# A change to a kernel

A Trainium2 kernel in raw Bass. Each change is traced through the code before it is run; then its result is given, and at the end why.

## The inputs

From the reference program:

~~~python
D_MODEL = 1024
BATCH = 1
SEQ = 256
DEPTH = 2
N_EVEN = (DEPTH + 1) // 2
N_ODD = DEPTH // 2
D_PLE = 256
D_FF = 2816
EPS = 1e-6
N_NORMS = 5
NEG_BIG = -1e30
F_MIN = 1e-6
LB_MAX = 0.999
A_HEADS = 8
A_HEAD_DIM = 64
A_WIDTH = A_HEADS * A_HEAD_DIM
A_CHUNK = 128
B_HEADS = 4
B_KEY_DIM = 128
B_VAL_DIM = 128
B_KW = B_HEADS * B_KEY_DIM
B_VW = B_HEADS * B_VAL_DIM
B_CHUNK = 64
EVEN_IN = 2 * A_WIDTH + 2 * B_KW + 2 * B_VW
EVEN_OUT = A_WIDTH + B_VW
C_HEADS = 8
C_NOPE = 128
C_ROPE = 64
C_V = 128
C_QK = C_NOPE + C_ROPE
Q_LORA = 384
KV_LORA = 256
ODD_IN = Q_LORA + KV_LORA + C_ROPE
ATTN_BLOCK = 128
ROPE_THETA = 10000.0
ATTN_SCALE = C_QK ** -0.5
DEPTH_2 = 1
ATTN_HEADS = 6
ATTN_HEAD_DIM = 64
ATTN_WIDTH = ATTN_HEADS * ATTN_HEAD_DIM
MOBA_BLOCK = 256
MOBA_TOPK = 3
MOBA_QUERY_CHUNK = 64
SSD_HEADS = 6
SSD_HEAD_DIM = 64
SSD_WIDTH = SSD_HEADS * SSD_HEAD_DIM
SSD_GROUPS = 2
SSD_STATE = 128
SSD_CONV = 4
SSD_CHUNK = 128
XBC_WIDTH = SSD_WIDTH + 2 * SSD_GROUPS * SSD_STATE
def setup_inputs(seed=0):
    out = dict(first_inputs(seed))
    for name, value in second_inputs(seed + 1).items():
        if name != "x":
            out[name + "_2"] = value
    return out
def setup_inputs(seed=0):
    import zlib
    import numpy as np
    out = dict(_drawn_inputs(seed))
    spreads = {}
    factors = {'gmlp_v_norm': 8.0,
     'gmlp_b_s': 8.0,
     'hgrn_out_norm': 8.0,
     'mla_q_a_norm': 8.0,
     'mla_kv_a_norm': 8.0,
     'mla_q_norm': 8.0,
     'mla_k_norm': 8.0,
     'conv_b_2': 7.12,
     'd_skip_2': 23.657,
     'ssd_norm_2': 15.111,
     'norm_ffn_2': 2.918,
     'norm_mix_2': 3.086,
     'dt_bias_2': 2.812,
     'a_log_2': 3.428,
     'pool_scale_2': 8.0}
    for name, (base, spread) in spreads.items():
        noise = np.random.default_rng([zlib.crc32(name.encode()), seed]).standard_normal(out[name].shape)
        drawn = base * np.exp(spread * noise) if base else spread * noise
        out[name] = __import__('jax').numpy.asarray(drawn.astype(out[name].dtype))
    for name, factor in factors.items():
        out[name] = (out[name] * factor).astype(out[name].dtype)
    return out
~~~

## The kernel

This version passes the check below. Parts that the changes do not touch are left out, as marked.

~~~python
import math
from contextlib import ExitStack
import concourse.bass as bass
from concourse import mybir
class Steps:
    def __init__(self, sem, names, calls=1):
        self.sem, self.names, self.calls, self.said = sem, names, calls, 0
    def after(self, name, call=0):
        return call * len(self.names) + self.names.index(name) + 1
    def done(self, instruction, name, call=0):
        self.said += 1
        assert self.said == self.after(name, call), (name, self.names[(self.said - 1) % len(self.names)])
        instruction.then_inc(self.sem, 1)
def build_block(nc, io, out):
# ... lines 15 to 20 left out
    FF = io["ffn_w_gate"].shape[3]
    HC = 256
    NCH = FF // HC
# ... lines 24 to 27 left out
    FFN_SLOTS = 3 * NCH
# ... lines 29 to 48 left out
    with ExitStack() as stack:
# ... lines 50 to 109 left out
        first_low = sem("first_low")
        high_ready = sem("high_ready")
        split_ready = sem("split_ready")
        weights_used = sem("weights_used")
        x_loaded = sem("x_loaded")
        params_loaded = sem("params_loaded")
        gains_rows_loaded = sem("gains_rows_loaded")
        rows_loaded = sem("rows_loaded")
        ident_ready = sem("ident_ready")
        consts_ready = sem("consts_ready")
        cols_turned = sem("cols_turned")
        cols_ready = sem("cols_ready")
        x_ready = sem("x_ready")
        half_ready = sem("half_ready")
        r_steps = sem("r_steps")
        sq_ready = sem("sq_ready")
        rstd_ready = sem("rstd_ready")
        rows_ready = sem("rows_ready")
        turned = sem("turned")
        cols_high = sem("cols_high")
        cols_low = sem("cols_low")
        pair_high = sem("pair_high")
        column_high = sem("column_high")
        pair_low = sem("pair_low")
        silu_ready = sem("silu_ready")
        prod_ready = sem("prod_ready")
        prod_turned = sem("prod_turned")
        blocks_ready = sem("blocks_ready")
        blocks_out = sem("blocks_out")
        blocks_moved = sem("blocks_moved")
        prod_high = sem("prod_high")
        prod_low = sem("prod_low")
        gain_loaded = sem("gain_loaded")
        stored = sem("stored")
        lb_steps = sem("lb_steps")
        sum_loaded = [sem(f"sum_loaded{j}") for j in range(2)]
        sum_ready, sum_high, sum_low = sem("sum_ready"), sem("sum_high"), sem("sum_low")
        last_sum_ready = sem("last_sum_ready")
        sums_used = sem("sums_used")
        mix_diag, mix_row, mix_ready = sem("mix_diag"), sem("mix_row"), sem("mix_ready")
        mix_taken, mix_high, mix_low = sem("mix_taken"), sem("mix_high"), sem("mix_low")
        evicted, combined = sem("evicted"), sem("combined")
        act_chain, dve_chain, pool_chain = sem("act_chain"), sem("dve_chain"), sem("pool_chain")
        class Chain:
            def __init__(self, s):
                self.sem, self.n = s, 0
            def __call__(self, eng, instruction):
                self.n += 1
                instruction.then_inc(self.sem, 1)
                eng.wait_ge(self.sem, self.n)
        act_link, dve_link, pool_link = Chain(act_chain), Chain(dve_chain), Chain(pool_chain)
        def load_slot(sp, n, pieces):
            if n >= RING:
                sp.wait_ge(split_ready, n - RING + 1)
            assert len(pieces) == 2
            for dst, src in pieces:
                sp.dma_start(dst, src).then_inc(raw_loaded[n % RING], 16)
        def loads_through(n):
            return len([m for m in range(n % RING, n + 1, RING) if m not in summed])
        def raw_view(n, k, w):
            return raw[:, n % RING, 0:k * w].rearrange("p (k n) -> p k n", k=k)
        width = [SLOT] * total
        for s, name in enumerate(PLAN):
            if name == "mla":
                width[base[s] + 2] = 8 * 192
                for j in (3, 6, 7, 8):
                    width[base[s] + j] = 3 * 384
            if name == "hybrid":
# ... lines 178 to 184 stand in the diff
                ORDER += [("b11", c), ("b21", c), ("b22", c), ("d", waiting.pop(0)), ("sum", c)]
                waiting, c = waiting + [c + 1, c], c + 2
            else:
                ORDER += [("a", c), ("b", c)]
                if len(waiting) > 1:
                    ORDER.append(("d", waiting.pop(0)))
                waiting, c = waiting + [c], c + 1
        LAST_DOWN = [ORDER[-1][1]] + waiting
        ORDER += [("d", w) for w in waiting]
        assert len(ORDER) == FFN_SLOTS
        PLACE = {what: i for i, what in enumerate(ORDER)}
        TURN = [c for kind, c in ORDER if kind == "d"]
        summed = [base[s] + PLACE["sum", g] for s, name in enumerate(PLAN) if name == "ffn" for g in PAIRS]
        spare = {base[s] + u: u for s in range(1, len(PLAN)) if PLAN[s - 1] == "ple" for u in range(2)}
        def high_of(n):
            return spare_h[:, spare[n], :] if n in spare else wh[:, n % RING, :]
        def low_of(n):
            return spare_l[:, spare[n], :] if n in spare else wl[:, n % RING, :]
        def first_part(t, n, j):
            return t[:, n, j * SLOT // 2:(j + 1) * SLOT // 2]
        def split_high(act, n):
            if n < 2:
                act.wait_ge(first_loaded[n], 32)
                nc.scalar.activation(first_part(wh, n, 0), first_part(raw, n, 0), ACT.Copy).then_inc(first_high, 1)
                act.wait_ge(raw_loaded[n], 32)
                nc.scalar.activation(first_part(wh, n, 1), first_part(raw, n, 1), ACT.Copy).then_inc(high_ready, 1)
                return
            if n in summed:
                act.wait_ge(last_sum_ready, summed.index(n) + 1)
            else:
                act.wait_ge(raw_loaded[n % RING], 32 * loads_through(n))
            if n >= RING and n not in spare:
                act.wait_ge(weights_used, n - RING + 1)
            nc.scalar.activation(high_of(n)[:, 0:width[n]], raw[:, n % RING, 0:width[n]], ACT.Copy)\
              .then_inc(high_ready, 1)
        def split_low(dve, n):
            if n < 2:
                for j, (ready, done) in enumerate(((first_high, first_low), (high_ready, split_ready))):
                    dve.wait_ge(ready, n + 1)
                    nc.vector.tensor_tensor(first_part(wl, n, j), first_part(raw, n, j), first_part(wh, n, j).bitcast(f32),
                                            ALU.subtract).then_inc(done, 1)
                return
            dve.wait_ge(high_ready, n + 1)
            nc.vector.tensor_tensor(low_of(n)[:, 0:width[n]], raw[:, n % RING, 0:width[n]],
                                    high_of(n)[:, 0:width[n]].bitcast(f32), ALU.subtract)\
              .then_inc(split_ready, 1)
        class Ahead:
            def __init__(self, split):
                self.split, self.n = split, 0
            def through(self, eng, n):
                while self.n <= min(n, total - 1):
                    self.split(eng, self.n)
                    self.n += 1
            def before(self, eng, n):
                self.through(eng, n + RING - 1)
        act_ahead, dve_ahead = Ahead(split_high), Ahead(split_low)
        def take_slot(pe, n):
            pe.wait_ge(split_ready, n + 1)
        def product(o, xh, xl, a, b, first, last, onto=False):
            nc.tensor.matmul(o, xh, b, start=first, stop=False, skip_group_check=onto)
            nc.tensor.matmul(o, xh, a, start=False, stop=False, skip_group_check=onto)
            return nc.tensor.matmul(o, xl, a, start=False, stop=last, skip_group_check=onto)
        def product_high(o, xh, a, b, first):
            nc.tensor.matmul(o, xh, a, start=first, stop=False)
            nc.tensor.matmul(o, xh, b, start=False, stop=False)
        def product_low(o, xl, a, last):
            return nc.tensor.matmul(o, xl, a, start=False, stop=last)
        def high_by(pe, s, c, banks_n):
# ... lines 253 to 502 left out
        def ffn_load(sp, n, f, w_gate, w_up, w_down):
# ... lines 504 to 519 left out
            for i, (kind, c) in enumerate(ORDER):
# ... lines 521 to 539 left out
                for q, g in enumerate(PAIRS):
                    if 0 <= i - PAIR_LOADS[g] < 4:
                        sp.wait_ge(weights_used, n + 2)
                        load_far(sp, len(PAIRS) * f + q, g, *divmod(i - PAIR_LOADS[g], 2))
        PAIR_LOADS = {g: max(6, PLACE["a", g - 2]) for g in PAIRS}
        def early_low(c, k):
            return TURN.index(c) - 2 > TURN.index(k) + 1
        def gate_banks(c):
            if c == 1:
                return (2, 3)
            return (1, 2) if c - 2 in PAIRS else (0, 1)
        def far(c):
            return c - 1 in PAIRS
# ... lines 553 to 557 left out
        def product_rows(c, tt):
            if far(c):
                return (far_0, far_1)[tt]
            if c in PAIRS:
                return (bank(0), near_1)[tt]
            return bank(gate_banks(c)[tt])
        def row_scale(c, tt):
            return 1.0 if far(c) or (c in PAIRS and tt == 1) else rstd[:, tt:tt + 1]
# ... lines 566 to 575 left out
        def ffn_pe(pe, n, s, f):
# ... lines 577 to 580 left out
            def down(c, halfway=None):
                first, last, place = c == 0, c == NCH - 1, n + PLACE["d", c]
                h, l = (last_h, last_l) if last else product_home(c)
                pe.wait_ge(prod_low, f * NCH + TURN.index(c) + 1)
# ... lines 585 to 664 left out
            def plain(c, between=None):
                if c - 2 in PAIRS:
                    pe.wait_ge(combined, 5 * (len(PAIRS) * f + PAIRS.index(c - 2)) + 4)
                elif c > 1:
                    pe.wait_ge(prod_ready, f * NCH + TURN.index(0 if c == 2 else c - 1) + 1)
# ... lines 670 to 697 left out
            def pair(c):
                q = len(PAIRS) * f + PAIRS.index(c)
                near = [of_tile(v, 0, 0) for v in (hth, htl)], [of_tile(v, 0, 1) for v in (hth, htl)]
                pe.wait_ge(prod_ready, f * NCH + TURN.index(c - 1))
# ... lines 702 to 704 left out
                pe.wait_ge(prod_ready, f * NCH + TURN.index(c - 1) + 1)
# ... lines 706 to 723 left out
            while c < NCH - 1:
                if c in PAIRS:
# ... lines 726 to 735 left out
            def turn_last():
                pe.wait_ge(prod_ready, (f + 1) * NCH)
# ... lines 738 to 741 left out
            plain(NCH - 1)
# ... lines 743 to 746 left out
            down(NCH - 1)
        def ffn_act(act, n, s, f):
            def silu(c, tiles=None):
                for tt in tiles or product_tiles(c):
                    if far(c):
                        act.wait_ge(combined, 5 * pair_of(c - 1) + (4, 3)[tt])
                    elif c in PAIRS:
                        act.wait_ge(prod_ready, f * NCH + TURN.index(c))
                        if tt == 1:
                            act.wait_ge(combined, 5 * pair_of(c) + 5)
                    else:
                        act.wait_ge(weights_used, n + PLACE["b", c] + 1)
                    nc.scalar.activation(silu_g[:, tt, :], product_rows(c, tt)[:, 0:HC], ACT.Silu, scale=row_scale(c, tt)).then_inc(silu_ready, 1)
            def pair_of(c):
                return len(PAIRS) * f + PAIRS.index(c)
            def moves(c):
                return f * (NCH - 1) + TURN.index(c) + 1
# ... lines 764 to 766 left out
            def move_in(c):
                act.wait_ge(blocks_out, 16 * moves(c))
                if TURN.index(c) > 1:
                    act.wait_ge(prod_low, f * NCH + TURN.index(c) - 1)
                act.dma_start(moved_home(c).rearrange("p (q c) -> p q c", q=4),
                              bounce[TURN.index(c) % 2].rearrange("(q n) (r c) -> (n r) q c", q=4, r=4)).then_inc(blocks_moved, 16)
# ... lines 773 to 804 left out
            if s + 1 in ple_of:
                ple_fetch(act, ple_of[s + 1])
            act_ahead.through(act, n + 3)
            if s == 0:
                act.wait_ge(cols_turned, 2)
                nc.scalar.activation(cols[:, MIX2:ROWS_A], ps[:, 5, MIX2:ROWS_A], ACT.Copy).then_inc(cols_ready, 1)
                nc.scalar.activation(conv_cols[:, :], ps[:, 5, P:P + ROWS_B], ACT.Copy).then_inc(cols_ready, 1)
                act.wait_ge(lb_steps, 1)
                nc.scalar.activation(lb[:, 1, :], lb[:, 0, :], ACT.Exp).then_inc(lb_steps, 1)
            rms(act, s)
            def next_of(c):
                return TURN[TURN.index(c) + 1]
            silu(0)
            act_ahead.through(act, n + 4)
            move_out(0)
            act_ahead.through(act, n + 5)
            move_in(0)
            silu(1)
            act_ahead.through(act, n + 6)
            move_out(1)
            high(0)
            c = 2
            while c < NCH - 1:
                if c in PAIRS:
                    k = ORDER[PLACE["b22", c] + 1][1]
                    evict(c, 0)
                    through("d", k)
                    evict(c, 1)
                    move_out(c - 1)
                    through("sum", c)
                    act_ahead.through(act, n + PLACE["sum", c] + 1)
                    move_in(c - 1)
                    silu(c + 1)
                    act_ahead.through(act, n + PLACE["sum", c] + 2)
                    move_out(c + 1)
                    silu(c)
                    high(next_of(k))
                    act_ahead.through(act, n + PLACE["sum", c] + 3)
                    move_in(c + 1)
                    move_out(c)
                    if early_low(c, k):
                        high(TURN[TURN.index(c) - 2])
                    c += 2
                    continue
                k = ORDER[PLACE["b", c] + 1][1]
                act_ahead.through(act, n + PLACE["a", c] + 3)
                if c == 2:
                    move_in(1)
                silu(c)
                if c - 2 in PAIRS:
                    move_in(c - 2)
                if c + 1 in PAIRS:
                    sum_high_of(c + 1, 2, HIGH1, SUM1)
                if c > 2:
                    high(next_of(k))
                act_ahead.through(act, n + PLACE["b", c] + 3)
                if c + 1 in PAIRS:
                    sum_high_of(c + 1, 3, HIGH2, SUM3)
                else:
                    move_out(c)
                if c == 2:
                    high(1)
                act_ahead.through(act, n + PLACE["d", k] + 3)
                if c == 2:
                    mix_high_parts()
                if c + 1 not in PAIRS:
                    move_in(c)
                if c + 2 in PAIRS:
                    sum_high_of(c + 2, 1, HIGH3, SUM2)
                c += 1
            act_ahead.through(act, n + PLACE["a", c] + 3)
            if len(LAST_DOWN) < 5:
                high(LAST_DOWN[1])
            silu(c)
            for k, after in zip(LAST_DOWN, LAST_DOWN[2:-1]):
                act_ahead.through(act, n + PLACE["d", k] + 2)
                high(after)
            act_ahead.through(act, n + FFN_SLOTS)
            high_turned(1, 2, last_h)
            if s + 1 in ple_of:
                act.wait_ge(prod_low, f * NCH + NCH - 2)
                turn_act(act, s + 1, 0, 2, dst=p_high, banks=(3,))
            act_ahead.before(act, n + FFN_SLOTS - 1)
        def ffn_dve(dve, n, s, f):
            def multiply(c):
                for i, tt in enumerate(product_tiles(c)):
                    dve.wait_ge(silu_ready, TT * (f * NCH + TURN.index(c)) + i + 1)
                    m = nc.vector.scalar_tensor_tensor(out=prod[:, tt, :], in0=product_rows(c, tt)[:, HC:2 * HC], scalar=row_scale(c, tt),
                                                       in1=silu_g[:, tt, :], op0=ALU.mult, op1=ALU.mult)
                m.then_inc(prod_ready, 1)
            def turn_blocks(c):
                dve.wait_ge(prod_ready, f * NCH + TURN.index(c) + 1)
                if TURN.index(c) > 0:
                    dve.wait_ge(blocks_out, 16 * (f * (NCH - 1) + TURN.index(c)))
                nc.vector.transpose(prod_blocks.rearrange("p (r g t) -> p g r t", r=4, g=4),
                                    prod[:, :, :].rearrange("p t (k n r) -> p (t k) r n", k=2, r=4)).then_inc(blocks_ready, 1)
            def low(c):
                h, l = product_home(c)
                dve.wait_ge(prod_high, f * NCH + TURN.index(c) + 1)
                nc.vector.tensor_tensor(prod_tiles(l), moved_tiles(c), prod_tiles(h).bitcast(f32), ALU.subtract).then_inc(prod_low, 1)
            def low_turned(c, b, to, high):
                dve.wait_ge(prod_high, c + (f * NCH + 1))
                nc.vector.tensor_tensor(to[:, :, :], bank(b).rearrange("p (t k) -> p t k", t=TT),
                                        high[:, :, :].bitcast(f32), ALU.subtract).then_inc(prod_low, 1)
            def pair_of(c):
                return len(PAIRS) * f + PAIRS.index(c)
            def row_diagonals():
                rms(dve, s)
                for tt in range(TT):
                    m = nc.vector.tensor_scalar(diag[:, tt, :], ident[:, :], rstd[:, tt:tt + 1], None, ALU.mult)
                m.then_inc(mix_diag, 1)
            def turned_rows():
                dve_link(dve, nc.vector.tensor_tensor(rows_turned, hth[:, :, :].bitcast(f32), htl[:, :, :].bitcast(f32), ALU.add))
            def mix_rows():
                v = rows_turned
                dve.wait_ge(mix_row, f + 1)
                nc.vector.tensor_tensor(v, v, repeated(bank(7, T), 1, KT), ALU.mult).then_inc(mix_taken, 1)
            def mix():
                v = rows_turned
                dve.wait_ge(mix_taken, f + 1)
                a11, a12, a21, a22 = (v[:, 4 * half:4 * half + 4, tt * P:(tt + 1) * P] for tt in range(TT) for half in range(2))
                nc.vector.tensor_tensor(mixed(2), a11, a21, ALU.subtract)
                dve_link(dve, nc.vector.tensor_tensor(mixed(0), a21, a22, ALU.subtract))
                dve_link(dve, nc.vector.tensor_tensor(mixed(1), mixed(0), a11, ALU.subtract))
                nc.vector.tensor_tensor(mixed(3), mixed(1), a12, ALU.add).then_inc(mix_ready, 1)
            def mix_low_parts():
                dve.wait_ge(mix_high, f + 1)
                nc.vector.tensor_tensor(arena_r[:, MIX:MIX + 4 * 512], arena[:, MIX:MIX + 4 * 512],
                                        arena_r[:, MIX_HIGH:MIX_HIGH + 4 * 512].bitcast(f32), ALU.subtract)
                at = MIX_HIGH + 4 * 512
                nc.vector.tensor_tensor(arena_r[:, MIX + 4 * 512:MIX + 5 * 512].rearrange("p (k t) -> p k t", k=4), rows_turned[:, 4:KT, P:T],
                                        arena_r[:, at:at + 512].bitcast(f32).rearrange("p (k t) -> p k t", k=4), ALU.subtract).then_inc(mix_low, 1)
            def raw_of(kind, c):
                p = n + PLACE[kind, c]
                dve.wait_ge(raw_loaded[p % RING], 32 * loads_through(p))
                return raw[:, p % RING, :]
            def sum_of(at):
                return arena[:, at:at + SLOT]
            def far_sum(c):
                q = pair_of(c)
                for loaded in sum_loaded:
                    dve.wait_ge(loaded, 32 * (q + 1))
                dve.wait_ge(mix_low, f + 1)
                nc.vector.tensor_tensor(sum_of(SUM2), sum_of(SUM3), sum_of(SUM1), ALU.add).then_inc(sum_ready, 1)
            def near_sums(c):
# ... lines 950 to 995 left out
                dve.wait_ge(cols_ready, 3)
                nc.vector.tensor_tensor(lb[:, 0, :], cols[:, LB:LB + 4], cols[:, LB:LB + 4], ALU.subtract).then_inc(lb_steps, 1)
            multiply(0)
            row_diagonals()
            if s == 0:
                dve.wait_ge(lb_steps, 2)
                dve_link(dve, nc.vector.reciprocal(lb[:, 2, :], lb[:, 1, :]))
                dve_link(dve, nc.vector.tensor_tensor(lb[:, 2, :], lb[:, 2, :], lb[:, 1, :], ALU.mult))
                dve_link(dve, nc.vector.tensor_tensor(lb[:, 0, :], lb[:, 2, :], lb[:, 2, :], ALU.subtract))
                dve_link(dve, nc.vector.tensor_scalar(lb[:, 0, :], lb[:, 0, :], 0.0, 0.999, ALU.max, ALU.min))
                dve_link(dve, nc.vector.tensor_scalar(lb[:, 1, :], lb[:, 0, :], -1.0, 1.0, ALU.mult, ALU.add))
            def next_of(c):
                return TURN[TURN.index(c) + 1]
            turn_blocks(0)
            dve_ahead.through(dve, n + 5)
            multiply(1)
            turn_blocks(1)
            turned_rows()
            mix_rows()
            dve_ahead.through(dve, n + 6)
            low(0)
            mix()
            c = 2
            while c < NCH - 1:
                if c in PAIRS:
                    k = ORDER[PLACE["b22", c] + 1][1]
                    through("d", k)
                    combine(c, 0)
                    through("sum", c)
                    combine(c, 1)
                    combine(c, 2)
                    combine(c, 3)
                    dve_ahead.through(dve, n + PLACE["sum", c] + 1)
                    multiply(c + 1)
                    turn_blocks(c + 1)
                    combine(c, 4)
                    dve_ahead.through(dve, n + PLACE["sum", c] + 2)
                    multiply(c)
                    turn_blocks(c)
                    dve_ahead.through(dve, n + PLACE["sum", c] + 3)
                    low(next_of(k))
                    if early_low(c, k):
                        low(TURN[TURN.index(c) - 2])
                    c += 2
                    continue
                k = ORDER[PLACE["b", c] + 1][1]
                if c + 1 in PAIRS:
                    near_sums(c + 1)
                    sum_low_of(c + 1, 1, HIGH3, SUM2)
                dve_ahead.through(dve, n + PLACE["a", c] + 3)
                multiply(c)
                if c + 1 in PAIRS:
                    sum_low_of(c + 1, 2, HIGH1, SUM1)
                else:
                    turn_blocks(c)
                if c > 2:
                    low(next_of(k))
                dve_ahead.through(dve, n + PLACE["b", c] + 3)
                if c == 2:
                    low(1)
                if c + 1 in PAIRS:
                    last_sum(c + 1)
                    sum_low_of(c + 1, 3, HIGH2, SUM3)
                    turn_blocks(c)
                dve_ahead.through(dve, n + PLACE["d", k] + 3)
                if c == 2:
                    mix_low_parts()
                if c + 2 in PAIRS:
                    far_sum(c + 2)
                c += 1
            dve_ahead.through(dve, n + PLACE["a", c] + 3)
            if len(LAST_DOWN) < 5:
                low(LAST_DOWN[1])
            multiply(NCH - 1)
            for k, after in zip(LAST_DOWN, LAST_DOWN[2:-1]):
                dve_ahead.through(dve, n + PLACE["d", k] + 2)
                low(after)
            dve_ahead.through(dve, n + FFN_SLOTS)
            low_turned(NCH - 1, 2, last_l, last_h)
            if s + 1 in ple_of:
                turn_dve(dve, s + 1, 0, 2, dst=p_low, dst_h=p_high, banks=(3,))
            if s != FINAL:
                add_result(dve, s, 0.5 if f < 4 else 1.0)
        rows_turned = arena[:, SUM2:SUM2 + KT * T].rearrange("p (k t) -> p k t", k=KT)
        FFN_BANKS = (2, 3, 4, 6)
        def after_ple(s):
            return s > 0 and PLAN[s - 1:s + 1] == ["ple", "ffn"]
        last_h, last_l = hth[:, KT - 2:KT, :], htl[:, KT - 2:KT, :]
        FFN_GAIN = [GAINS, GAINS + 2 * KT, GAINS + 5 * KT, GAINS + 7 * KT, FFN2]
        fs = {s: PLAN[:s].count("ffn") for s in range(len(PLAN))}
        FINAL = len(PLAN) - 1
        final_ready = sem("final_ready")
        FIN_DVE = Steps(sem("final_dve"), ["sum0", "sum1a", "sum1b"])
        FIN_ACT = Steps(sem("final_act"), ["square0", "square1a", "square1b"])
        FIN_POOL = Steps(sem("final_pool"), ["rstd0", "rstd1"])
        final_sq = arena[:, 1536:1536 + TT * D].rearrange("p (t n) -> p t n", t=TT)
        last_sq = arena[:, 4096:4097]
        ple_gate = Steps(sem("ple_act"), ["sigmoid00", "sigmoid01", "squares00", "squares01",
                                          "sigmoid10", "sigmoid11", "squares10", "squares11"], 2)
        ple_vector = Steps(sem("ple_dve"), ["product00", "product01", "gained00", "gained01",
                                            "product10", "product11", "gained10", "gained11"], 2)
        ple_rstd = Steps(sem("ple_pool"), ["rstd0", "rstd1"], 2)
        p_loaded = sem("p_loaded")
        tile_ready = sem("tile_ready")
        p_rows = arena[:, 0:TT * HC].rearrange("p (t n) -> p t n", t=TT)
        ple_sq = arena[:, 1536:1536 + TT * D].rearrange("p (t n) -> p t n", t=TT)
        gained = arena[:, 5120:5120 + TT * D].rearrange("p (t n) -> p t n", t=TT)
        ple_ms = arena[:, 4096:4096 + 2 * TT]
        ple_warm = arena[:, 4104:4105]
        ple_rs = arena[:, 4100:4100 + TT]
        gain_row = arena[:, 512:512 + D]
        ples = {s: PLAN[:s].count("ple") for s in range(len(PLAN))}
        ple_of = {s: ples[s] for s in range(len(PLAN)) if PLAN[s] == "ple"}
        def ple_fetch(act, l):
            act.dma_start(gain_row[:, :], io["norm_gains"][l, 4:5, :].partition_broadcast(P)).then_inc(gain_loaded, 16)
            act.dma_start(p_rows, io["p"][l, 0].rearrange("(t p) n -> p t n", p=P)).then_inc(p_loaded, 16)
        def ple_load(sp, s, l):
            n = base[s]
            v = io["ple_w_proj"][l].rearrange("(k p) n -> p k n", p=P)
            load_slot(sp, n, [(raw_view(n, 2, D)[:, j:j + 1, :], v[:, j:j + 1, :]) for j in range(2)])
            load_square(sp, n + 1, io["ple_w_gate"][l])
        PLE_BANKS = (4, 6, 5, 7)
        def ple_pe(pe, s, l):
            n = base[s]
            turn_x(pe, s, 0, PLE_BANKS[0])
            turn_x(pe, s, 1, PLE_BANKS[1])
            turned_by(pe, s, 0, 1)
            take_slot(pe, n)
            for tt in range(TT):
                for kk in range(2):
                    for half in range(2):
                        c = kk * D + half * 512
                        m = product(bank(2 * tt + half), p_high[:, kk, tt * P:(tt + 1) * P], p_low[:, kk, tt * P:(tt + 1) * P],
                                    wh[:, n % RING, c:c + 512], wl[:, n % RING, c:c + 512], kk == 0, kk == 1)
                if tt == 0:
                    turn_x(pe, s, 2, PLE_BANKS[2])
                    turn_x(pe, s, 3, PLE_BANKS[3])
            m.then_inc(weights_used, 1)
            turned_by(pe, s, 1, 4)
            def gate_piece(j, kk, half, tt):
                k, at, r = 2 * j + kk, kk * D + half * 512, (n + 1 + j) % RING
                return product(bank(4 + 2 * tt + half), hth[:, k, tt * P:(tt + 1) * P], htl[:, k, tt * P:(tt + 1) * P],
                               wh[:, r, at:at + 512], wl[:, r, at:at + 512], k == 0, k == KT - 1)
            for j in range(2):
                take_slot(pe, n + 1 + j)
# ... lines 1141 to 1663 left out
        MH, NOPE, ROPE, QL, KVL = 8, 128, 64, 384, 256
# ... lines 1665 to 1668 left out
        m_q = ar(TT * MH * QK, "p (t h d) -> p t h d", t=TT, h=MH)
        m_qr = ar(TT * MH * ROPE, "p (t h d) -> p t h d", t=TT, h=MH)
        m_k = ar(TT * MH * NOPE, "p (t h d) -> p t h d", t=TT, h=MH)
        m_krot = ar(TT * MH * ROPE, "p (t h d) -> p t h d", t=TT, h=MH)
        m_v = ar(TT * MH * NOPE, "p (t h d) -> p t h d", t=TT, h=MH)
        m_qt = ar(MH * T, "p (h t) -> p h t", h=MH)
        m_kt = ar(MH * T, "p (h t) -> p h t", h=MH)
        m_qrt = ar(MH * T, "p (h t) -> p h t", h=MH)
        m_krt = ar(MH // 2 * T, "p (h t) -> p h t", h=MH // 2)
# ... lines 1678 to 1685 left out
        m_ss = ar(2 * TT * MH, "p (a t h) -> p a t h", a=2, t=TT)
        m_rs = ar(2 * TT * MH, "p (a t h) -> p a t h", a=2, t=TT)
# ... lines 1688 to 1695 left out
        m_ksq = xn[:, :, :].rearrange("p t (h d) -> p t h d", h=MH)
        ML_PE = Steps(sem("mla_pe"), ["k_turned0", "k_rope_turned0", "q_turned0", "scores0", "scores1", "q_turned1", "k_turned1",
                                      "k_rope_turned1", "turned0", "scores2", "turned1", "scores3", "output0", "q_turned2"]
                      + ["turned2", "scores4", "output1"]
                      + [v for h in range(3, MH + 1) for v in [f"turned{h}"] * (h < MH) + [f"scores{h + 2}"] * (h + 2 < MH)
                         + [f"output{h - 1}"]])
        ML_ACT = Steps(sem("mla_act"), ["sin", "c0", "c_sq_q", "c1", "c_sq_kv", "q0", "q_sq0", "k0", "k_sq0", "v0", "v1", "q1", "k_sq1",
                                        "q_sq1", "k_cols0", "q_cols0", "q2", "q_sq2", "probs0", "q_cols1", "probs1", "q3", "columns0",
                                        "k_cols1", "columns1", "probs2", "row_high0", "q_odd_cols", "q_cols2", "q_cols3", "probs3", "q_sq3"]
                       + [v for h in range(2, MH) for v in [f"columns{h}", f"row_high{h - 1}"] + [f"probs{h + 2}"] * (h + 2 < MH)]
                       + [f"row_high{MH - 1}"])
        ML_DVE = Steps(sem("mla_dve"), ["angles", "k_rotated", "q_rope0", "q_squares0", "k_squares0", "k_scaled0", "k_rope0", "k1",
# ... lines 1708 to 1711 left out
                       + [v for h in range(2, MH) for v in [f"max{h + 2}"] * (h + 2 < MH) + [f"row_low{h - 1}"]
                          + [f"scaled{h + 2}"] * (h + 2 < MH)]
                       + [f"row_low{MH - 1}"])
# ... lines 1715 to 1734 left out
        def mla_pe(pe, s):
# ... lines 1736 to 1824 left out
            def output(h):
                after_act(f"columns{h}")
                if h >= 1:
                    after_dve(f"row_low{h - 1}")
# ... lines 1829 to 1832 left out
            def out_product(h, half, tts=range(TT)):
                place = n + 9 + h // 2
                if half == 0:
                    after_dve(f"row_low{h}")
# ... lines 1837 to 1839 left out
                for tt in tts:
                    m = product(bank(4 + 2 * tt + half), hth[:, h, tt * P:(tt + 1) * P], htl[:, h, tt * P:(tt + 1) * P],
                                wh[:, place % RING, at:at + 512], wl[:, place % RING, at:at + 512], h == 0, h == MH - 1)
                if h == MH - 1 and half == 0:
# ... lines 1844 to 1868 left out
            for h in range(2, MH):
# ... lines 1870 to 1879 left out
                if h + 2 < MH:
# ... lines 1881 to 1884 left out
            output(MH - 1)
            out_product(MH - 2, 0)
            out_product(MH - 1, 0)
            out_product(MH - 2, 1)
            turn_ahead(pe, s + 1)
            out_product(MH - 1, 1)
        def mla_act(act, s):
# ... lines 1892 to 2009 left out
            for h in range(2, MH):
                columns(h)
                row_high(h - 1)
                if h + 2 < MH:
# ... lines 2014 to 2017 left out
            row_high(MH - 1)
# ... lines 2019 to 2043 left out
        def mla_dve(dve, s):
# ... lines 2045 to 2118 left out
            def maxima(h):
                if h % 2 == 0:
                    dve.wait_ge(ML_POOL.sem, ML_POOL.after(f"q_rstd{h // 2}"))
                after_pe(f"scores{h}")
                pr, sm, b = m_probs[h % 2], m_small[h % 4], S_BANKS[h % 2]
                nc.vector.scalar_tensor_tensor(out=pr[:, 0:P], in0=ps[:, b, 0:P], scalar=m_rs[:, 0, 0, h:h + 1],
                                               in1=causal[:, 0:P], op0=ALU.mult, op1=ALU.add)
                dve_link(dve, nc.vector.scalar_tensor_tensor(out=pr[:, P:3 * P], in0=ps[:, b, P:3 * P], scalar=m_rs[:, 0, 1, h:h + 1],
                                                             in1=causal[:, P:3 * P], op0=ALU.mult, op1=ALU.add))
                nc.vector.tensor_reduce(sm[:, 0:1], pr[:, 0:P], AX.X, ALU.max, negate=True)
                ML_DVE.done(nc.vector.tensor_reduce(sm[:, 1:2], pr[:, P:3 * P], AX.X, ALU.max, negate=True), f"max{h}")
            def scaled(h):
                after_act(f"probs{h}")
                pr, sm = m_probs[h % 2], m_small[h % 4]
                dve_link(dve, nc.vector.reciprocal(sm[:, 4:6], sm[:, 2:4]))
                nc.vector.tensor_scalar(pr[:, 0:P], pr[:, 0:P], sm[:, 4:5], None, ALU.mult)
                ML_DVE.done(nc.vector.tensor_scalar(pr[:, P:3 * P], pr[:, P:3 * P], sm[:, 5:6], None, ALU.mult), f"scaled{h}")
            def row_low(h):
                after_act(f"row_high{h}")
                ML_DVE.done(nc.vector.tensor_tensor(htl[:, h, :], ps[:, 1, 0:T], hth[:, h, :].bitcast(f32), ALU.subtract), f"row_low{h}")
            after_act("c1")
            dve_link(dve, nc.vector.tensor_tensor(m_qr[:, :, 0, :], m_kr, m_kr, ALU.mult))
            dve_link(dve, nc.vector.tensor_reduce(m_krs, m_qr[:, :, 0, :], AX.X, ALU.add))
            ML_DVE.done(rotate(m_rtmp[:, 1], m_kr.unsqueeze(2), 1, m_rtmp[:, 0]), "k_rotated")
            dve.wait_ge(ML_DVE.sem, ML_DVE.after("k_rotated"))
            turn_dve(dve, s, 1, 5, QA, banks=(0, 1, 6), part=(2, 3))
            dve_ahead.through(dve, n + 5)
            q_rope(0)
            q_squares(0)
            dve_ahead.through(dve, n + 6)
            k_squares(0)
            dve_ahead.through(dve, n + 7)
            k_scale(0)
            dve.wait_ge(weights_used, n + 6)
            kv = ps[:, 4:8, :].rearrange("p b n -> p (b n)").rearrange("p (t h d) -> p t h d", t=TT, h=4)
            for dst, part in ((m_k, slice(0, NOPE)), (m_v, slice(NOPE, 2 * NOPE))):
                m = nc.vector.tensor_scalar(dst[:, 1, 4:8, :], kv[:, 1, :, part], m_crs[:, TT + 1:TT + 2], None, ALU.mult)
            ML_DVE.done(m, "k1")
            dve_ahead.through(dve, n + 8)
            k_rope_cols(0, 4)
            q_rope_cols(0, 6)
            q_rope(1)
            q_squares(1)
            k_squares(1)
            maxima(0)
            maxima(1)
            k_scale(1)
            q_rope_cols(1, 6)
            scaled(0)
            scaled(1)
            q_rope(2)
            k_rope_cols(1, 5)
            maxima(2)
            q_rope(3)
            scaled(2)
            row_low(0)
            q_rope_cols(2, 6, 2)
            dve_ahead.through(dve, n + 9)
            maxima(3)
            q_squares(2)
            scaled(3)
            q_squares(3)
            for h in range(2, MH):
                if h + 2 < MH:
                    maxima(h + 2)
                row_low(h - 1)
                if h in (3, 5):
                    dve_ahead.through(dve, n + 9 + h // 2)
                if h + 2 < MH:
                    scaled(h + 2)
            dve_ahead.through(dve, n + 12)
            dve_ahead.through(dve, n + 13)
            row_low(MH - 1)
            add_result(dve, s, 1.0)
        GH, GD = 6, 64
        SH, SD, SG, SN, CONV = 6, 64, 2, 128, 4
        SR = SH // SG
        XT = 7
        PADC, PADP = 4, 16
        ar = Arena()
        h_u = ar(TT * 1536, "p (t n) -> p t n", t=TT)
        h_x = ar(XT * (T + PADC), "p (k t) -> p k t", k=XT)
        h_c = ar(XT * T, "p (k t) -> p k t", k=XT)
        h_p = ar(2 * (T + PADP), "p (k t) -> p k t", k=2)
        h_sum = [ar(2 * (T + PADP), "p (k t) -> p k t", k=2) for _ in range(2)]
        h_diff = ar(2 * T, "p (k t) -> p k t", k=2)
        h_count = ar(2 * T, "p (k t) -> p k t", k=2)
        h_pw = ar(2 * P, "p (k d) -> p k d", k=2)
        h_tri = ar(P)
        h_neg = ar(P)
        h_decay = ar(TT * SH * P, "p (n l) -> p n l", l=P)
        h_xs = ar(TT * SH * SD, "p (t n) -> p t n", t=TT)
        h_xdt = ar(TT * SH * SD, "p (t n) -> p t n", t=TT)
        h_b = ar(SG * SN, "p (g n) -> p g n", g=SG)
        h_xw = ar(SH * SD)
        h_state = ar(SH * SD)
        h_qkt = ar(6 * T, "p (k t) -> p k t", k=6)
        h_y = ar(TT * SH * SD, "p (t n) -> p t n", t=TT)
        h_prow = ar(TT * HC, "p (t n) -> p t n", t=TT)
        h_ysq = ar(TT * SH * SD, "p (t n) -> p t n", t=TT)
        h_z = ar(TT * SH * SD, "p (t n) -> p t n", t=TT)
        h_probs = [ar(3 * P) for _ in range(2)]
        h_probs_t = [ar(3 * P) for _ in range(2)]
        h_small = [ar(6) for _ in range(4)]
        N12 = TT * SH
        h_raw, h_abs, h_e, h_s, h_s2, h_q, h_dt, h_da, h_acum, h_eacum = (ar(N12) for _ in range(10))
        h_ea = ar(SH)
        h_yss, h_yrs = ar(4), ar(4)
        HY_PE = Steps(sem("hyb_pe"), ["p_turned", "xs_turned", "cumulated", "cb_pool", "qk_turned", "state", "pool_turned", "k_turned",
                                      "y"])
        HY_ACT = Steps(sem("hyb_act"), ["ea", "p_rows", "conv", "u2", "silu_z", "xs_rows", "exp_dt", "u0", "decay", "exp_acum",
                                        "qk_cols", "u1", "pool_high", "k_cols"])
        HY_DVE = Steps(sem("hyb_dve"), ["xa", "xb", "conv", "dt_raw", "abs", "tail", "diff", "da", "xdt", "acum", "decay", "xw",
                                        "scores", "state", "pool_low", "y_diag", "y_off"])
        HY_POOL = Steps(sem("hyb_pool"), ["tri", "counts", "causal", "y_rstd"])
        pw_loaded = sem("pool_w_loaded")
        HA_PE = Steps(sem("hyb_attn_pe"), ["scores0", "scores1", "turned0", "scores2", "output0", "turned1", "scores3", "output1",
                                           "turned2", "scores4", "rows_turned0", "output2", "turned3", "scores5", "output3",
                                           "turned4", "rows_turned1", "output4", "turned5", "output5", "ssd_turned", "rest_turned"])
        HA_ACT = Steps(sem("hyb_attn_act"), ["probs0", "columns0", "probs1", "columns1", "probs2", "columns2", "row_high0", "probs3",
                                             "columns3", "probs4", "columns4", "row_high1", "probs5", "columns5", "ssd_high",
                                             "rest_high"])
        HA_DVE = Steps(sem("hyb_attn_dve"), ["max0", "max1", "max2", "rows0", "max3", "rows1", "row_low0", "y_squares", "max4", "rows2",
                                             "max5", "rows3", "row_low1", "rows4", "y_rows", "rows5", "ssd_low", "rest_low"])
        def hyb_q(h, a):
            return h_qkt[64 * (h % 2):64 * (h % 2) + 64, 3 * a + h // 2, :]
        def hybrid_load(sp, s):
            n, w = base[s], io["w_in_2"][0]
            load_columns(sp, n, w, 1536, 512)
            load_columns(sp, n + 2, w, 2048, 384)
            load_columns(sp, n + 4, w, 2432, 262)
            for j, c0 in enumerate((1024, 0, 512)):
                load_columns(sp, n + 6 + 2 * j, w, c0, 512)
            load_square(sp, n + 12, io["w_out_2"][0], OUT_ORDER)
        OUT_ORDER = (3, 0, 2, 1)
        def hybrid_pe(pe, s):
            n = base[s]
            for u in range(2):
                half_tile(pe, s, 1, u)
            for half in range(2):
                take_slot(pe, n + half)
                outs = [bank(4 + j, T) for j in range(4)]
                a, b = ([[t[:, kk * 512 + j * P:kk * 512 + (j + 1) * P] for j in range(4)] for kk in range(4)]
                        for t in (high_of(n + half), low_of(n + half)))
# ... lines 2263 to 2383 left out
            def attn_output(h):
                pe.wait_ge(HA_ACT.sem, HA_ACT.after(f"columns{h}"))
                if h in (2, 4):
                    pe.wait_ge(HA_DVE.sem, HA_DVE.after(f"row_low{h // 2 - 1}"))
# ... lines 2388 to 2551 left out
        def hybrid_dve(dve, s):
# ... lines 2553 to 2682 left out
            def row_low(j):
                dve.wait_ge(HA_ACT.sem, HA_ACT.after(f"row_high{j}"))
                HA_DVE.done(low(j, 1, ps[:, 3, T:2 * T]), f"row_low{j}")
# ... lines 2686 to 2696 left out
            row_low(0)
# ... lines 2698 to 2704 left out
            row_low(1)
# ... lines 2706 to 2905 left out
~~~

## The check

Each version is built for the chip and then run in the instruction-level simulator with its race detector on. The run must end, and the outputs must be finite and agree with the reference within bounds. A version can fail by a data race, a semaphore race, a deadlock, NaN or inf, wrong values, a read of memory that it has not written, or a refusal by the build. The simulator fills memory that was never written with NaN and refuses most reads of bytes that still belong to an earlier tile. The race detector takes semaphore waits and drains, with what follows from them, as order. Queue order serves between TensorE's matmuls and transposes, except in the row-tile case below; on another engine it does not order a compute instruction's write after an earlier compute instruction's read, whatever the distance. It also counts as data races, when nothing orders them, two engines on one PSUM bank and 32-partition quadrant, reads included; two matmuls from different row tiles of one tiling mode into one bank and quadrant; and two Pool instructions in which different Q7 cores both read or both write the same 16 partitions, the cores being counted from each operand's start partition. A wait on an engine's compute instruction covers its earlier compute instructions. Most reads of SBUF or PSUM bytes last written under another tensor's name are refused, padding included.

## Change 1, to the kernel above

~~~diff
--- before.py
+++ after.py
@@ -178,7 +178,7 @@
                 for j in range(2):
                     width[base[s] + 2 + j] = 4 * 384
                     width[base[s] + 4 + j] = 4 * 262
-        PAIRS = (5,)
+        PAIRS = (4, 8)
         ORDER, waiting, c = [], [], 0
         while c < NCH:
             if c in PAIRS:
~~~

### Trace

1. The diff has one hunk: `PAIRS = (5,)` becomes `PAIRS = (4, 8)`. It alters `ORDER`, `PLACE`, `TURN`, `LAST_DOWN`, `summed`, `PAIR_LOADS`, `gate_banks`, `far` and every per-engine branch on `PAIRS`. The semaphores touched include `combined`, `sum_loaded`, `sum_ready`, `last_sum_ready`, `prod_ready`, `blocks_out`, `blocks_moved`, `prod_high` and `prod_low`.

2. `NCH = 2816 // 256 = 11`. Running the loop by hand: a0 b0 a1 b1 a2 b2 d0 a3 b3 d1 fill places 0 to 9. Pair 4 gives b11 b21 b22 d2 sum at 10 to 14, with waiting [3,5,4]. Then a6 b6 d3, a7 b7 d5 take 15 to 20. Pair 8 gives three b slots, d4 and sum at 21 to 25, with waiting [6,7,9,8]. Then a10 b10 d6, and the tail d7 d9 d8 d10. The length is 33 = `FFN_SLOTS`, so the assert holds.

3. `TURN` = 0,1,2,3,5,4,6,7,9,8,10. `LAST_DOWN` = [6,7,9,8,10], length 5. `PAIR_LOADS` needs `PLACE["a", 2]` = 4, raised to 6, and `PLACE["a", 6]` = 15. Both keys exist.

4. Does the early pair starve DVE? At the end of c = 2, `far_sum(4)` waits on `sum_loaded` from loads at places 6 to 9. DVE has already split through d0 + 3 = 9, and `mix_low` is raised just before by `mix_low_parts`. ACT's `sum_high_of(4, 1, ...)` follows `mix_high_parts`. No cycle shows in the printed lines. `load_far` and its guards for the second pair's sums are left out.

5. Does the DVE order match `TURN`? `multiply` runs 0,1,2,3, then 5,4, then 6,7, then 9,8, then 10. `turn_blocks` runs 0,1,2,3,5,4,6,7,9,8. These agree with the counts `f * NCH + TURN.index(c)`.

6. Are all `high` calls made with a five-entry `LAST_DOWN`? In pair 4, k = 2: `high(3)`, and `early_low` asks 5 - 2 > 3, false. At c = 6, k = 3 gives `high(5)`; at c = 7, k = 5 gives `high(4)`. In pair 8, k = 4 gives `high(6)`, and `early_low` asks 9 - 2 > 6, true, so `high(7)`. The tail zips [6,7,...] with [9,8], giving `high(9)` and `high(8)`. All ten are present, and `low` mirrors them.

7. Are all moves made? `move_out` on ACT: 0, 1, 2, then pair 4: 3, 5, 4, then 6, then pair 8: 7, 9, 8. That is ten, in `TURN` order.

8. `move_in` on ACT: 0; at c = 2, 1 and 2; pair 4: `move_in(c - 1)` = 3 and `move_in(c + 1)` = 5; at c = 6, `if c - 2 in PAIRS: move_in(c - 2)` gives 4, then `move_in(6)`; c = 7 gives none; pair 8 gives 7 and 9. A pair branch never moves its own c in. It relies on the next plain trip.

9. After pair 8, `c += 2` makes c = 10, and `while c < NCH - 1` is false. The tail of `ffn_act` is printed: `act_ahead.through`, the skipped `high(LAST_DOWN[1])`, `silu(c)`, the zip loop, `high_turned`. It holds no `move_in(8)`. With pair 5 the next plain trip was c = 7, inside the loop, so `move_in(5)` was issued. Now only nine of ten moves occur per FFN.

10. What meets the missing move? `move_in` alone raises `blocks_moved` in the printed code, by 16. In the first FFN it stops at 144, while chunk 8 has `moves(8)` = 10, that is 160. The body of `high` is among the left-out lines, but it is the natural consumer of `moved_home(c)` and of `blocks_moved`. With that wait, ACT stops in `high(8)`; DVE stops at `prod_high` and PE at `prod_low` for chunk 8. No later instruction on ACT's queue could supply the move before this.

11. If `high` did not wait for the full count, it would split an older chunk's data in that home, giving wrong values. The Trainium skill's DMA page says only the full increment means that data has landed, so a wait on the full multiple of 16 is what the code's `moves` count serves.

12. Remaining places: PE's `plain(10)` waits `combined` for pair 8 at 5·(2f+1)+4, which `combine` on DVE can reach. Arena overlaps of the earlier sums and banks at the tail depend on left-out lines. The certain fault on every schedule is the absent tenth `move_in`; the forecast is a hang in the first FFN, with a race in the unseen sum buffers a lesser possibility.

Verdict before the run: it deadlocks (chance of passing: 5 in 100).

### Result

The version deadlocked.

~~~text
DeadlockException: Deadlock detected!
simulate(): machine quiescent with 25 timeline(s) still parked — deadlock:
  core 0 I-1393: parked on SemWait { wait: SyncWait { sync_type: semaphore, id: 135, ant_name: Some("blocks_moved"), wait_mode: sem_ge_imm, wait_value: Some(160), wait_reg: None }, receive_overhead_ns: 4 }
  core 0 I-176: parked on SemWait { wait: SyncWait { sync_type: semaphore, id: 108, ant_name: Some("split_ready"), wait_mode: sem_ge_imm, wait_value: Some(33), wait_reg: None }, receive_overhead_ns: 0 }
  core 0 I-3283: parked on SemWait { wait: SyncWait { sync_type: semaphore, id: 136, ant_name: Some("prod_high"), wait_mode: sem_ge_imm, wait_value: Some(10), wait_reg: None }, receive_overhead_ns: 7 }
  core 0 I-6036: parked on SemWait { wait: SyncWait { sync_type: semaphore, id: 137, ant_name: Some("prod_low"), wait_mode: sem_ge_imm, wait_value: Some(10), wait_reg: None }, receive_overhead_ns: 12 }
[cut]
~~~

## Trying a fix

Steps 9 and 10 found it: `move_in(8)` is absent. I-1393 wants `blocks_moved` at 160, ten moves of 16, and nine give 144; `prod_high` and `prod_low` at 10 wait behind it. The tail must issue that move before `high(8)`, and `high(9)` should stay ahead of it.

~~~diff
--- before.py
+++ after.py
@@ -879,4 +879,6 @@
             for k, after in zip(LAST_DOWN, LAST_DOWN[2:-1]):
                 act_ahead.through(act, n + PLACE["d", k] + 2)
+                if after in PAIRS and after == c - 2:
+                    move_in(after)
                 high(after)
             act_ahead.through(act, n + FFN_SLOTS)
~~~

The tenth move lands directly before the parked wait. Its own waits can pass: `move_out(8)` is issued in the pair branch, and `low(7)` there gives the eighth `prod_low`. Standing after `high(9)`, it likely cannot fill that wait's 144. The deadlock may have hidden a race over the sum buffers or banks of the second pair, whose guards are left out; that is the main risk. Chance of passing: 56 in 100.

The patched version passed the check.

The pass confirms that the missing tenth move was the fault, and the patch cures it with `PAIRS = (4, 8)` whole; no chip ran it. The order after `high(9)` keeps move 8 from counting towards the wait for 144; the plain trip issues `move_in(c - 2)` before its `high`. That ACT waits in `high` remains a reading of left-out lines.

## Why change 1 failed

The rule comes from the code: work that a pair trip leaves to the next trip has to be issued once per FFN, also when no trip follows. In the passing kernel, pair 5 was followed by plain trip c = 7 inside the loop, which issued `move_in(5)`.

A chip would hang too, since no instruction supplies the missing 16. The Trainium skill's hang page lists unsatisfiable waits as a cause.

The trace in hindsight. Steps 8 to 10 decided it, and the message shows waits for the tenth `blocks_moved`, `prod_high` and `prod_low`, which are the counts of chunk 8; it names no engine, and DVE and PE follow from the printed `low` and `down`. The order, `TURN`, the ten `high` calls and the ten `move_out` calls recount as written.

Step 10 rested on the left-out body of `high`; the message settles that a wait for the tenth move exists. Step 11's stale-data branch was a guess and did not arise. The doubts of steps 4 and 12 over left-out sum loads, arena overlaps and banks are settled for the simulator only: the patched version keeps `PAIRS = (4, 8)` and showed no such race.

To carry over. When a change moves a special loop trip to the last position, check whether work it defers to the following trip is also done in the tail after the loop. Count that work per pass against the highest wait value.
